# A change to a kernel

A Trainium2 kernel in raw Bass for eight cores. Each change is traced through the code before it is run; then its result is given, and at the end why.

## The inputs

From the reference program:

~~~python
D_MODEL = 1024
BATCH = 4
SEQ = 8192
DEPTH = 1
MIX_WIDTH = D_MODEL
ATTN_WIDTH = MIX_WIDTH // 2
SSM_WIDTH = MIX_WIDTH - ATTN_WIDTH
HEAD_DIM = 64
N_HEADS = ATTN_WIDTH // HEAD_DIM
DILATED_BRANCHES = ((128, 1), (512, 4), (2048, 16))
BLOCK = 128
SSM_GROUP = 16
N_SSM_GROUPS = SSM_WIDTH // SSM_GROUP
STATE_DIM = 64
D_FF = 2816
IN_WIDTH = 3 * ATTN_WIDTH + SSM_WIDTH
NORM_EPS = 1e-6
DT_MIN = 1e-3
DT_MAX = 1e-1
def setup_inputs(seed: int = 0) -> dict:
    key = jax.random.key(seed)
    ks = jax.random.split(key, 24)
    f32 = jnp.float32
    L = DEPTH
    def nrm(k, shape, scale):
        return jax.random.normal(k, shape, f32) * scale
    def gain(k):
        return 1.0 + 0.05 * jax.random.normal(k, (L, D_MODEL), f32)
    n_idx = jnp.arange(STATE_DIM, dtype=f32)
    a_re = -0.5 + 0.01 * jax.random.normal(ks[9], (L, N_SSM_GROUPS, STATE_DIM), f32)
    a_im = math.pi * n_idx + 0.01 * jax.random.normal(ks[10], (L, N_SSM_GROUPS, STATE_DIM), f32)
    log_dt = jax.random.uniform(ks[11], (L, N_SSM_GROUPS), f32,
                                math.log(DT_MIN), math.log(DT_MAX))
    return {
        "x": jax.random.normal(ks[0], (BATCH, SEQ, D_MODEL), f32),
        "ffn1_pre_g": gain(ks[1]),
        "ffn1_w_in": nrm(ks[2], (L, D_MODEL, 2 * D_FF), D_MODEL ** -0.5),
        "ffn1_w_out": nrm(ks[3], (L, D_FF, D_MODEL), D_FF ** -0.5),
        "ffn1_post_g": gain(ks[4]),
        "mix_pre_g": gain(ks[5]),
        "w_mix_in": nrm(ks[6], (L, D_MODEL, IN_WIDTH), D_MODEL ** -0.5),
        "a_re": a_re,
        "a_im": a_im,
        "log_dt": log_dt,
        "b_re": nrm(ks[12], (L, N_SSM_GROUPS, STATE_DIM, SSM_GROUP), (2 * SSM_GROUP) ** -0.5),
        "b_im": nrm(ks[13], (L, N_SSM_GROUPS, STATE_DIM, SSM_GROUP), (2 * SSM_GROUP) ** -0.5),
        "c_re": nrm(ks[14], (L, N_SSM_GROUPS, SSM_GROUP, STATE_DIM), (2 * STATE_DIM) ** -0.5),
        "c_im": nrm(ks[15], (L, N_SSM_GROUPS, SSM_GROUP, STATE_DIM), (2 * STATE_DIM) ** -0.5),
        "d_skip": nrm(ks[16], (L, SSM_WIDTH), 1.0),
        "w_glu": nrm(ks[17], (L, SSM_WIDTH, SSM_WIDTH), SSM_WIDTH ** -0.5),
        "b_glu": nrm(ks[18], (L, SSM_WIDTH), 0.01),
        "w_mix_out": nrm(ks[19], (L, MIX_WIDTH, D_MODEL), MIX_WIDTH ** -0.5),
        "mix_post_g": gain(ks[20]),
        "ffn2_pre_g": gain(ks[21]),
        "ffn2_w_in": nrm(ks[22], (L, D_MODEL, 2 * D_FF), D_MODEL ** -0.5),
        "ffn2_w_out": nrm(ks[23], (L, D_FF, D_MODEL), D_FF ** -0.5),
        "ffn2_post_g": gain(ks[7]),
    }
~~~

## The kernel

This version passes the check below. Parts that the changes do not touch are left out, as marked.

~~~python
import numpy as np
from contextlib import ExitStack
import concourse.bass as bass
import concourse.mybir as mybir
from concourse.bass_utils import run_bass_kernel_spmd
F32 = mybir.dt.float32
BF16 = mybir.dt.bfloat16
AF = mybir.ActivationFunctionType
ALU = mybir.AluOpType
D = 1024
DFF = 2816
NF = DFF // 128
SEQ = 8192
HALF = 4096
T = 512
NT_ALL = SEQ // T
NT_OWN = HALF // T
EPS = 1e-6
NCORES = 8
# ... lines 20 to 23 left out
def dview(t, c0, nchunks, t0, ntok):
    return t[c0 * 128:(c0 + nchunks) * 128, t0:t0 + ntok].rearrange("(c p) t -> p c t", p=128)
def build():
    nc = bass.Bass("TRN2", target_bir_lowering=False)
    def ext(name, shape, dt=F32):
        return nc.dram_tensor(name, shape, dt, kind="ExternalInput").ap()
    def internal(name, shape, dt):
        return nc.dram_tensor(name, shape, dt, kind="Internal").ap()
    xT = ext("xT", [D, SEQ])
    gains = ext("gains", [128, 48])
    w1_in = ext("ffn1_w_in", [D, 2 * DFF])
    w1_out = ext("ffn1_w_out", [DFF, D])
    w2_in = ext("ffn2_w_in", [D, 2 * DFF])
    w2_out = ext("ffn2_w_out", [DFF, D])
# ... lines 38 to 45 stand in the diff
    ssm_v_d = ext("ssm_v", [128, 16])
    swap_d = ext("swapm", [128, 128])
    w_glu = ext("w_glu", [512, 512])
    sel_d = ext("sel", [128, 64 * 128])
    selT_d = ext("selT", [128, 64 * 128])
    cmask_d = ext("cmask", [128, 128])
    dstk_d = ext("dstk", [128, 32])
    w_mix_out = ext("w_mix_out", [D, D])
# ... lines 54 to 59 stand in the diff
        def sem(name):
            return gs.enter_context(nc.semaphore(name))
        ones = nc.alloc_sbuf_tensor("ones", [128, 128], BF16)
        gsb = nc.alloc_sbuf_tensor("gsb", [128, 48], F32)
        ghalf = nc.alloc_sbuf_tensor("ghalf", [128, 48], F32)
        s_ones, s_gsb, s_ghalf = sem("s_ones"), sem("s_gsb"), sem("s_ghalf")
        def gcol(tile_, gi, c):
            return tile_[:, gi * 8 + c:gi * 8 + c + 1]
# ... lines 68 to 79 left out
        def ffn_phase(nm, src, tiles, w_in, w_out, g_pre, g_post, store_x, next_g, store_h):
            n = len(tiles)
            nstore = [sum(1 for t in tiles[:i] if t[1] is not None) for i in range(n + 1)]
            with ExitStack() as st:
                def S(name, shape, dt):
                    return st.enter_context(nc.sbuf_tensor(nm + name, shape, dt))
                def PS(name):
                    return st.enter_context(nc.psum_tensor(nm + name, [128, T], F32))
# ... lines 88 to 105 left out
                s_win = [[sem("%s_win%d%d" % (nm, h, b)) for b in range(NB)] for h in range(2)]
                s_wout = [sem("%s_wout%d" % (nm, b)) for b in range(2)]
                s_x, s_xacc, s_st = sem(nm + "_x"), sem(nm + "_xacc"), sem(nm + "_st")
                s_sth = [sem("%s_sth%d" % (nm, i)) for i in range(2)]
                pe_g, pe_u, pe_y = sem(nm + "_pe_g"), sem(nm + "_pe_u"), sem(nm + "_pe_y")
                pe_sa, pe_sb = sem(nm + "_pe_sa"), sem(nm + "_pe_sb")
                act_g, act_y = sem(nm + "_act_g"), sem(nm + "_act_y")
                act_ra, act_rb = sem(nm + "_act_ra"), sem(nm + "_act_rb")
                dve_m, dve_qa, dve_qb = sem(nm + "_dve_m"), sem(nm + "_dve_qa"), sem(nm + "_dve_qb")
                dve_rc, dve_n, dve_r, dve_h = sem(nm + "_dve_rc"), sem(nm + "_dve_n"), sem(nm + "_dve_r"), sem(nm + "_dve_h")
# ... lines 116 to 134 left out
                def engines(block):
                    @block.gpsimd
                    def _(e):
                        wv = w_in.rearrange("(k p) f -> p k f", p=128)
                        for b in range(NB):
                            for h in range(2):
                                c0 = h * DFF + b * fb
# ... lines 142 to 362 left out
        def ssm_persist(st):
            def S(name, shape, dt):
                return st.enter_context(nc.sbuf_tensor("s2" + name, shape, dt))
# ... lines 366 to 370 left out
        def inproj_phase(W):
# ... lines 372 to 374 left out
            with ExitStack() as st:
                def S(name, shape, dt):
                    return st.enter_context(nc.sbuf_tensor("ip" + name, shape, dt))
                def PS(name):
                    return st.enter_context(nc.psum_tensor("ip" + name, [128, T], F32))
                wmi = S("w", [128, 8, 2048], BF16)
                hin = [S("h%d" % i, [128, 8, T], BF16) for i in range(2)]
                stg = [S("stg%d" % i, [128, 16, T], BF16) for i in range(2)]
                pp = [PS("p%d" % i) for i in range(4)]
# ... lines 384 to 400 left out
                s_w = [sem("ip_w%d" % b) for b in range(4)]
                s_h = [sem("ip_h%d" % i) for i in range(2)]
                s_st = [sem("ip_st%d" % i) for i in range(2)]
                s_par, s_idb = sem("ip_par"), sem("ip_idb")
                pe_p = sem("ip_pe_p")
                act_p, dve_p = sem("ip_act_p"), sem("ip_dve_p")
                g_dve, g_act, g_pe, g_bd = sem("g_dve"), sem("g_act"), sem("g_pe"), sem("g_bd")
                are, aim, ldt = prm[:, 0:32], prm[:, 32:64], prm[:, 64:96]
                dt_, lr, li, mag, angs, angc, m_, t1, t2, t3, wr, wi = [t[:] for t in tmpv]
                K0 = 7
                params = [(sv, ssm_v_d), (W["swp"], swap_d), (idf, ident_d), (prm, ssm_a_d),
                          (bab, ssm_b_d.rearrange("p (a g c) -> p a g c", a=2, g=32)),
# ... lines 413 to 418 stand in the diff
                PER = 5
                CH = {}
                def pw(k):
                    return POWr[:, K0 + k, :], POWi[:, K0 + k, :]
                def gen_dve(e):
                    cnt = 0
                    def go(ins):
                        nonlocal cnt
                        cnt += 1
                        ins.then_inc(g_dve, 1)
                        e.wait_ge(g_dve, cnt)
                    def tt(o, a, b, op):
# ... lines 431 to 578 left out
                def gen_act(e):
                    e.wait_ge(s_par, 16 * len(params))
                    e.activation(out=dt_, in_=ldt, func=AF.Exp).then_inc(g_act, 1)
# ... lines 582 to 584 left out
                    e.activation(out=mag, in_=lr, func=AF.Exp).then_inc(g_act, 1)
# ... lines 586 to 589 left out
                    for g in range(32):
                        yield
                        e.wait_ge(g_pe, g + 1)
                        e.activation(out=Bdec[:, g, :], in_=psF[:, 0:128], func=AF.Copy).then_inc(g_bd, 1)
# ... lines 594 to 622 left out
                def engines(block):
                    @block.gpsimd
                    def _(e):
# ... lines 626 to 628 left out
                        for b in range(4):
                            e.dma_start(out=wmi[:, :, b * 512:(b + 1) * 512], in_=wv[:, :, b * 512:(b + 1) * 512]).then_inc(s_w[b], 16)
                        e.wait_ge(s_idb, 32)
                    @block.sync
                    def _(e):
                        for t, d in params:
                            e.dma_start(out=t[:], in_=d).then_inc(s_par, 16)
                        for ti in range(NT_ALL):
                            if ti >= 2:
                                e.wait_ge(pe_p, first[ti - 1])
                            e.dma_start(out=hin[ti % 2][:], in_=dview(h2T, 0, 8, ti * T, T)).then_inc(s_h[ti % 2], 16)
                    @block.vector
                    def _(e):
                        gen = gen_dve(e)
                        m = 0
                        for ti in range(NT_ALL):
                            sl = ti % 2
                            for cc in range(c_lo(ti), 16):
# ... lines 647 to 653 stand in the diff
                                    else:
                                        e.tensor_copy(out=stg[sl][:, cc, :], in_=pp[m % 4][:]).then_inc(dve_p, 1)
                                m += 1
                                advance(gen, PER)
                        advance(gen, 1 << 30)
                    @block.scalar
                    def _(e):
                        gen = gen_act(e)
                        m = 0
                        for ti in range(NT_ALL):
                            sl = ti % 2
                            for cc in range(c_lo(ti), 16):
# ... lines 666 to 672 stand in the diff
                                    else:
                                        e.activation(out=stg[sl][:, cc, :], in_=pp[m % 4][:], func=AF.Copy).then_inc(act_p, 1)
                                m += 1
# ... lines 676 to 686 stand in the diff
                        m = 0
                        for ti in range(NT_ALL):
                            sl = ti % 2
                            e.wait_ge(s_h[sl], 16 * (ti // 2 + 1))
                            for cc in range(c_lo(ti), 16):
                                if m >= 4:
# ... lines 693 to 700 stand in the diff
                        advance(gen, 1 << 30)
# ... lines 702 to 876 stand in the diff
            with ExitStack() as st:
                def S(name, shape, dt):
                    return st.enter_context(nc.sbuf_tensor("s2" + name, shape, dt))
                def PS(name):
                    return st.enter_context(nc.psum_tensor("s2" + name, [128, T], F32))
                sel = S("sel", [128, 64, 128], BF16)
# ... lines 883 to 887 left out
                uT = S("uT", [128, SEQ], BF16)
# ... lines 889 to 895 left out
                s_sel, s_u, s_so = sem("s2_sel"), sem("s2_u"), sem("s2_so")
                pe_a, pe_y = sem("s2_pe_a"), sem("s2_pe_y")
                act_v, dve_v = sem("s2_act_v"), sem("s2_dve_v")
                act_y, dve_y = sem("s2_act_y"), sem("s2_dve_y")
                dve_R, dve_t = sem("s2_dve_R"), sem("s2_dve_t")
                act_g, dve_g, pe_g = sem("s2_act_g"), sem("s2_dve_g"), sem("s2_pe_g")
# ... lines 902 to 934 left out
                def engines(block):
# ... lines 936 to 946 left out
                    def _(e):
# ... lines 948 to 954 left out
                        for q in range(4):
                            e.wait_ge(s_u, 16 * (q + 1))
                            for pr in range(4):
                                for m, kind, ab, hf, i in items(q, pr):
# ... lines 959 to 962 left out
                                    if kind == "U":
                                        for s_ in range(8):
                                            ins = e.matmul(pt[:], lhsT=sel[:, gm * 8 + s_, :], rhs=uv[:, hf * 8:(hf + 1) * 8, s_, :], start=(s_ == 0), stop=(s_ == 7))
# ... lines 966 to 1095 left out
        def outproj_phase():
            with ExitStack() as st:
                def S(name, shape, dt):
                    return st.enter_context(nc.sbuf_tensor("op" + name, shape, dt))
# ... lines 1100 to 1117 left out
                def engines(block):
# ... lines 1119 to 1124 left out
                    def _(e):
                        for ti in range(NT_OWN):
                            sl = ti % 2
# ... lines 1128 to 1134 left out
                    def _(e):
                        for b in range(2):
                            e.wait_ge(s_w[b], 16)
                        for ti in range(NT_OWN):
                            sl = ti % 2
                            e.wait_ge(s_c[sl], 16 * (ti // 2 + 1))
                            for j in range(8):
# ... lines 1142 to 1144 left out
                                for k in range(8):
                                    ins = e.matmul(pY[m % 2][:], lhsT=wmo[:, k, j * 128:(j + 1) * 128], rhs=cin[sl][:, k, :], start=(k == 0), stop=(k == 7))
                                ins.then_inc(pe_y, 1)
# ... lines 1148 to 1150 left out
                            for c in range(8):
                                ins = e.matmul(pS[:], lhsT=ones[:], rhs=sq[:, c, :], start=(c == 0), stop=(c == 7))
                            ins.then_inc(pe_s, 1)
                    @block.scalar
                    def _(e):
                        for ti in range(NT_OWN):
                            for j in range(8):
# ... lines 1158 to 1161 left out
                                e.activation(out=ysb[:, j, :], in_=pY[m % 2][:], func=AF.Copy).then_inc(act_y, 1)
                            e.wait_ge(act_y, 8 * (ti + 1))
                            e.activation(out=sq[:], in_=ysb[:], func=AF.Square).then_inc(act_q, 1)
                            e.wait_ge(pe_s, ti + 1)
                            e.activation(out=rstd[:], in_=pS[:], func=AF.Sqrt, bias=EPS, scale=1.0 / D).then_inc(act_r, 1)
                            e.wait_ge(dve_o, 8 * (ti + 1))
                            e.dma_start(out=dview(x2T, 0, 8, ti * T, T), in_=xin[ti % 2][:]).then_inc(s_st[ti % 2], 16)
                        for sl in range(2):
                            e.wait_ge(s_st[sl], 16 * (NT_OWN // 2))
                    @block.vector
                    def _(e):
                        for ti in range(NT_OWN):
                            sl = ti % 2
                            e.wait_ge(act_r, ti + 1)
                            e.reciprocal(out=rstd[:], in_=rstd[:]).then_inc(dve_r, 1)
                            e.wait_ge(dve_r, ti + 1)
                            e.wait_ge(s_x[sl], 16 * (ti // 2 + 1))
                            for c in range(8):
# ... lines 1180 to 1182 left out
                                e.tensor_tensor(out=xin[sl][:, c, :], in0=xin[sl][:, c, :], in1=ysb[:, c, :], op=ALU.add).then_inc(dve_o, 1)
        dve_g2 = sem("s2_dve_rtmp")
# ... lines 1185 to 1200 left out
def make_inputs(inputs):
    x = np.asarray(inputs["x"], dtype=np.float32)
    g = np.zeros((128, 48), np.float32)
    for i, k in enumerate(["ffn1_pre_g", "ffn1_post_g", "mix_pre_g", "mix_post_g", "ffn2_pre_g", "ffn2_post_g"]):
        g[:, i * 8:(i + 1) * 8] = np.asarray(inputs[k], np.float32)[0].reshape(8, 128).T
    common = {
        "gains": g,
        "ffn1_w_in": np.ascontiguousarray(inputs["ffn1_w_in"][0], dtype=np.float32),
        "ffn1_w_out": np.ascontiguousarray(inputs["ffn1_w_out"][0], dtype=np.float32),
# ... lines 1210 to 1227 stand in the diff
    a_re = np.asarray(inputs["a_re"], f32)[0]
    a_im = np.asarray(inputs["a_im"], f32)[0]
    ldt = np.asarray(inputs["log_dt"], f32)[0]
    ssm_a = np.zeros((128, 96), f32)
    ssm_a[:, 0:32] = np.tile(a_re.T, (2, 1))
    ssm_a[:, 32:64] = np.tile(a_im.T, (2, 1))
# ... lines 1234 to 1236 left out
    ssm_b = np.stack([np.concatenate([b_re, b_im], 0), np.concatenate([b_im, b_re], 0)], axis=1)
    c_re = np.asarray(inputs["c_re"], f32)[0].transpose(2, 0, 1)
    c_im = np.asarray(inputs["c_im"], f32)[0].transpose(2, 0, 1)
    ssm_c = np.stack([np.concatenate([c_re, c_im], 0), np.concatenate([c_im, c_re], 0)], axis=1)
# ... lines 1241 to 1249 left out
    dstk = np.zeros((128, 32), f32)
    for g_ in range(32):
        dstk[:, g_] = dsk[16 * g_ + cc_]
    common.update({"sel": selm.reshape(128, -1), "selT": selTm.reshape(128, -1), "cmask": cmask, "dstk": dstk})
    ssm_v = np.zeros((128, 16), f32)
    ssm_v[:, 0:4] = np.asarray(inputs["d_skip"], f32)[0].reshape(4, 128).T
    ssm_v[:, 4:8] = np.asarray(inputs["b_glu"], f32)[0].reshape(4, 128).T
    ssm_v[:64, 8] = 1.0
    ssm_v[64:, 8] = -1.0
    ssm_v[:, 9] = -ssm_v[:, 8]
    swapm = np.zeros((128, 128), f32)
    swapm[np.arange(128), (np.arange(128) + 64) % 128] = 1.0
    common.update({"ssm_a": ssm_a, "ssm_b": np.ascontiguousarray(ssm_b.reshape(128, -1)),
# ... lines 1263 to 1269 stand in the diff
        xt = np.zeros((D, SEQ), np.float32)
        if hf == 0:
            xt[:, HALF:] = x[b, :HALF].T
        else:
# ... lines 1274 to 1280 stand in the diff
    nc = build()
    in_maps = make_inputs(inputs)
    res = run_bass_kernel_spmd(nc, in_maps, core_ids=list(range(NCORES)))
    out = np.zeros((4, SEQ, D), np.float32)
    for c in range(NCORES):
        b, hf = c // 2, c % 2
        out[b, hf * HALF:(hf + 1) * HALF] = res.results[c]["outT"].T
    return out
~~~

## The check

Each version is built for the chip and then run in the instruction-level simulator with its race detector on. The run must end, and the outputs must be finite and agree with the reference within bounds. A version can fail by a data race, a semaphore race, a deadlock, NaN or inf, wrong values, a read of memory that it has not written, or a refusal by the build. The simulator fills memory that was never written with NaN and refuses most reads of bytes that still belong to an earlier tile.

## Change 1, to the kernel above

~~~diff
--- before.py
+++ after.py
@@ -38,8 +38,7 @@
     outT = nc.dram_tensor("outT", [D, HALF], F32, kind="ExternalOutput").ap()
     w_mix_in = ext("w_mix_in", [D, 2048])
     ident_d = ext("ident", [128, 128])
-    atab_d = ext("atab", [128, 24 * 256])
-    btab_d = ext("btab", [128, 24 * 128])
+    base_d = ext("base", [128, 512])
     ssm_a_d = ext("ssm_a", [128, 96])
     ssm_b_d = ext("ssm_b", [128, 2 * 32 * 16])
     ssm_c_d = ext("ssm_c", [128, 2 * 32 * 16])
@@ -54,6 +53,8 @@
     x1T = internal("x1T", [D, HALF], F32)
     qkvuT = internal("qkvuT", [2048, SEQ], BF16)
     catT = internal("catT", [D, HALF], BF16)
+    vtokd = internal("vtokd", [4, SEQ - 2048, 128], BF16)
+    rdT = internal("rdT", [8, HALF], F32)
     x2T = internal("x2T", [D, HALF], F32)
     h2T = internal("h2T", [D, SEQ], BF16)
     with ExitStack() as gs:
@@ -413,6 +414,8 @@
                           (cab, ssm_c_d.rearrange("p (a g c) -> p a g c", a=2, g=32)), (cmask, cmask_d), (dstk, dstk_d)]
                 def c_lo(ti):
                     return 0 if ti >= NT_OWN else (4 if ti >= 4 else 12)
+                def landed(ti):
+                    return sum(1 if t < 4 else 6 for t in range(ti % 2, ti + 1, 2))
                 first = [0]
                 for ti in range(NT_ALL):
                     first.append(first[-1] + 16 - c_lo(ti))
@@ -647,7 +650,7 @@
                                 if m % 2 == 1:
                                     e.wait_ge(pe_p, m + 1)
                                     if ti >= 2:
-                                        e.wait_ge(s_st[sl], 16 * (ti // 2))
+                                        e.wait_ge(s_st[sl], 16 * landed(ti - 2))
                                     if cc >= 12:
                                         e.tensor_copy(out=stg[sl][:, cc, :].rearrange("p (s j) -> p s j", s=8),
                                                       in_=pp[m % 4][:].rearrange("p (j s) -> p s j", s=8)).then_inc(dve_p, 1)
@@ -666,7 +669,7 @@
                                 if m % 2 == 0:
                                     e.wait_ge(pe_p, m + 1)
                                     if ti >= 2:
-                                        e.wait_ge(s_st[sl], 16 * (ti // 2))
+                                        e.wait_ge(s_st[sl], 16 * landed(ti - 2))
                                     if cc >= 12:
                                         e.activation(out=stg[sl][:, cc, :].rearrange("p (s j) -> p s j", s=8),
                                                      in_=pp[m % 4][:].rearrange("p (j s) -> p s j", s=8), func=AF.Copy).then_inc(act_p, 1)
@@ -676,11 +679,16 @@
                                 advance(gen, PER)
                             e.wait_ge(act_p, first[ti + 1] // 2)
                             e.wait_ge(dve_p, first[ti + 1] // 2)
-                            e.dma_start(out=dview(qkvuT, c_lo(ti), 16 - c_lo(ti), ti * T, T),
-                                        in_=stg[sl][:, c_lo(ti):16, :]).then_inc(s_st[sl], 16)
+                            if ti >= 4:
+                                e.dma_start(out=dview(qkvuT, c_lo(ti), 8 - c_lo(ti), ti * T, T),
+                                            in_=stg[sl][:, c_lo(ti):8, :]).then_inc(s_st[sl], 16)
+                                for hp in range(4):
+                                    e.dma_start(out=vtokd[hp, ti * T - 2048:ti * T - 2048 + T, :].rearrange("(a p) c -> p a c", p=128),
+                                                in_=stg[sl][:, 8:12, hp * 128:(hp + 1) * 128]).then_inc(s_st[sl], 16)
+                            e.dma_start(out=dview(qkvuT, 12, 4, ti * T, T), in_=stg[sl][:, 12:16, :]).then_inc(s_st[sl], 16)
                         advance(gen, 1 << 30)
-                        e.wait_ge(s_st[0], 16 * 8)
-                        e.wait_ge(s_st[1], 16 * 8)
+                        e.wait_ge(s_st[0], 16 * landed(14))
+                        e.wait_ge(s_st[1], 16 * landed(15))
                     @block.tensor
                     def _(e):
                         gen = gen_pe(e)
@@ -693,8 +701,11 @@
                                     e.wait_ge(act_p if m % 2 == 0 else dve_p, (m - 4) // 2 + 1)
                                 e.wait_ge(s_w[cc // 4], 16)
                                 for k in range(8):
-                                    ins = e.matmul(pp[m % 4][:], lhsT=wmi[:, k, cc * 128:(cc + 1) * 128], rhs=hin[sl][:, k, :],
-                                                   start=(k == 0), stop=(k == 7))
+                                    if 8 <= cc < 12:
+                                        lhsT, rhs = hin[sl][:, k, (cc - 8) * 128:(cc - 7) * 128], wmi[:, k, 1024:1536]
+                                    else:
+                                        lhsT, rhs = wmi[:, k, cc * 128:(cc + 1) * 128], hin[sl][:, k, :]
+                                    ins = e.matmul(pp[m % 4][:], lhsT=lhsT, rhs=rhs, start=(k == 0), stop=(k == 7))
                                 ins.then_inc(pe_p, 1)
                                 m += 1
                                 advance(gen, PER)
@@ -702,175 +713,224 @@
         def attn_phase():
             KW = SEQ - 2048
             BR = (1, 4, 16)
+            NU = 192
             with ExitStack() as st:
                 def S(name, shape, dt):
                     return st.enter_context(nc.sbuf_tensor("at" + name, shape, dt))
                 ident = S("ident", [128, 128], BF16)
-                atab = S("atab", [128, 24, 2, 128], F32)
-                btab = S("btab", [128, 24, 128], F32)
-                qT = S("qT", [128, HALF], BF16)
-                kT = S("kT", [128, KW], BF16)
-                vT = S("vT", [128, KW], BF16)
-                vtok = S("vtok", [128, 48, 2, 128], BF16)
-                acc = S("acc", [128, 2, HALF], F32)
-                sb = [S("sb%d" % i, [128, 2, 128], F32) for i in range(3)]
-                pT = [S("pT%d" % i, [128, 2, 128], BF16) for i in range(3)]
-                rd = S("rd", [128, T], F32)
-                ao = S("ao", [128, HALF], BF16)
-                psS = [st.enter_context(nc.psum_tensor("ats%d" % i, [128, 4, 128], F32)) for i in range(3)]
+                base = S("base", [128, 512], F32)
+                tab = [S("tab%d" % i, [128, 512], BF16) for i in range(3)]
+                qz = [[S("q%d%d" % (h, i), [128, HALF], BF16) for i in range(2)] for h in range(2)]
+                kT = [S("k%d" % i, [128, KW], BF16) for i in range(2)]
+                vt = [S("v%d" % i, [128, 48, 256], BF16) for i in range(2)]
+                acc = [S("acc%d" % i, [128, HALF], F32) for i in range(3)]
+                pT = [S("p%d" % i, [128, 1024], BF16) for i in range(3)]
+                den = S("den", [128, 32], F32)
+                rd = S("rd", [128, HALF // 2], F32)
+                psS = [st.enter_context(nc.psum_tensor("ats%d" % i, [128, 1024], F32)) for i in range(3)]
                 psO = [st.enter_context(nc.psum_tensor("ato%d" % i, [128, 512], F32)) for i in range(2)]
-                psT = [st.enter_context(nc.psum_tensor("att%d" % i, [128, 8, 128], BF16)) for i in range(2)]
-                s_c, s_id, s_vo = sem("at_c"), sem("at_id"), sem("at_vo")
-                s_q, s_k, s_v, s_ao = sem("at_q"), sem("at_k"), sem("at_v"), sem("at_ao")
-                pe_t, pe_s, pe_o = sem("at_pe_t"), sem("at_pe_s"), sem("at_pe_o")
-                act_t, act_e = sem("at_act_t"), sem("at_act_e")
-                dve_t, dve_b, dve_a, dve_z = sem("at_dve_t"), sem("at_dve_b"), sem("at_dve_a"), sem("at_dve_z")
-                LAG = 2
-                def blocks(d):
-                    return [(h2, r_, n_) for h2 in range(2) for r_ in range(d) for n_ in range(16 // d, 48 // d)]
+                s_id = sem("at_id")
+                s_base = sem("at_base")
+                s_q = [sem("at_q%d" % i) for i in range(2)]
+                s_k = [sem("at_k%d" % i) for i in range(2)]
+                s_v = [sem("at_v%d" % i) for i in range(2)]
+                s_dn, s_rw, s_rb = sem("at_dn"), sem("at_rw"), sem("at_rb")
+                s_ao = [sem("at_ao%d" % i) for i in range(3)]
+                z_dve, z_pool = sem("at_z_dve"), sem("at_z_pool")
+                pe_s, pe_o, act_e = sem("at_pe_s"), sem("at_pe_o"), sem("at_act_e")
+                dve_a, dve_rc, dve_z = sem("at_dve_a"), sem("at_dve_rc"), sem("at_dve_z")
+                dve_t = sem("at_dve_t")
+                units = []
+                for hp in range(4):
+                    for br, d in enumerate(BR):
+                        for h2 in range(2):
+                            if d == 16:
+                                units += [(hp, br, h2, (2 * v, 2 * v + 1), 1) for v in range(8)]
+                            else:
+                                units += [(hp, br, h2, (r,), n) for r in range(d) for n in range(16 // d, 48 // d, 4)]
+                def parts(res):
+                    if len(res) == 1:
+                        r = res[0]
+                        return [(r, 0, 0, 0, 2), (r, 1, 256, 1, 2), (r, 2, 512, 2, 2), (r, 3, 768, 3, 1), (r, -1, 896, 0, 1)]
+                    out = []
+                    for x, r in enumerate(res):
+                        out += [(r, 0, 512 * x, 0, 2), (r, 1, 512 * x + 256, 1, 1), (r, -1, 512 * x + 384, 0, 1)]
+                    return out
+                def slope8(g):
+                    h = (g // 6) * 2 + g % 2
+                    return 8.0 * 2.0 ** -(h + 1) * BR[(g // 2) % 3]
+                def last_unit(j):
+                    return (j // 2) * 48 + 32 + (j % 2) * 8 + 7
+                def rows_of(j):
+                    return slice(64, 128) if j % 2 == 0 else slice(0, 64)
+                def loads(nv):
+                    return sum((1, 4, 3)[k % 3] for k in range(nv % 2, nv + 1, 2))
                 @nc_block(nc)
                 def engines(block):
                     @block.gpsimd
                     def _(e):
                         e.dma_start(out=ident[:], in_=ident_d).then_inc(s_id, 16)
-                        e.memset(vtok[:, :, 0, 64:128], 1.0).then_inc(s_vo, 1)
-                        e.memset(vtok[:, :, 1, 0:64], 1.0).then_inc(s_vo, 1)
+                        for sl in range(2):
+                            e.memset(vt[sl][:, :, 0:64], 1.0).then_inc(z_pool, 1)
+                            e.memset(vt[sl][:, :, 192:256], 1.0).then_inc(z_pool, 1)
+                        for j in range(8):
+                            rows = rows_of(j)
+                            dr = 0 if j % 2 == 0 else 64
+                            e.wait_ge(dve_a, last_unit(j) + 1)
+                            if j >= 1:
+                                e.wait_ge(s_rw, 16 * j)
+                            e.dma_start(out=den[:], in_=acc[j % 3][dr:dr + 1, :].rearrange("o (p c) -> o p c", p=128)).then_inc(s_dn, 16)
+                            e.wait_ge(dve_rc, j + 1)
+                            e.dma_start(out=rdT[j:j + 1, :].rearrange("o (p c) -> (o p) c", p=128), in_=den[:]).then_inc(s_rw, 16)
+                            e.wait_ge(s_rw, 16 * (j + 1))
+                            for hf in range(2):
+                                if j >= 1 or hf:
+                                    e.wait_ge(dve_z, 2 * j + hf)
+                                e.dma_start(out=rd[rows, :], in_=rdT[j:j + 1, hf * 2048:hf * 2048 + 2048].to_broadcast([64, 2048])).then_inc(s_rb, 16)
+                            e.wait_ge(dve_z, 2 * (j + 1))
+                            e.dma_start(out=catT[j * 64:j * 64 + 64, :], in_=acc[j % 3][rows, :]).then_inc(s_ao[j % 3], 16)
+                        for sl in range(3):
+                            e.wait_ge(s_ao[sl], 16 * len(range(sl, 8, 3)))
                     @block.sync
                     def _(e):
-                        e.dma_start(out=atab[:], in_=atab_d.rearrange("p (a b c) -> p a b c", a=24, b=2)).then_inc(s_c, 16)
-                        e.dma_start(out=btab[:], in_=btab_d.rearrange("p (a c) -> p a c", a=24)).then_inc(s_c, 16)
-                        for hp in range(4):
-                            if hp >= 1:
-                                e.wait_ge(pe_s, 192 * hp)
-                            e.dma_start(out=qT[:], in_=qkvuT[hp * 128:(hp + 1) * 128, HALF:SEQ]).then_inc(s_q, 16)
-                            e.dma_start(out=kT[:], in_=qkvuT[512 + hp * 128:512 + (hp + 1) * 128, 2048:SEQ]).then_inc(s_k, 16)
-                            if hp >= 1:
-                                e.wait_ge(pe_t, 36 * hp)
-                            e.dma_start(out=vT[:], in_=qkvuT[1024 + hp * 128:1024 + (hp + 1) * 128, 2048:SEQ]).then_inc(s_v, 16)
+                        def load_qk(hp):
+                            sl = hp % 2
+                            if hp >= 2:
+                                e.wait_ge(pe_s, 48 * (hp - 1))
+                            e.dma_start(out=kT[sl][:], in_=qkvuT[512 + hp * 128:512 + (hp + 1) * 128, 2048:SEQ]).then_inc(s_k[sl], 16)
+                            for h2 in range(2):
+                                e.dma_start(out=qz[h2][sl][h2 * 64:h2 * 64 + 64, :],
+                                            in_=qkvuT[hp * 128 + h2 * 64:hp * 128 + h2 * 64 + 64, HALF:SEQ]).then_inc(s_q[sl], 16)
+                        e.dma_start(out=base[:], in_=base_d).then_inc(s_base, 16)
+                        load_qk(0)
+                        for nv in range(12):
+                            hp, d = nv // 3, BR[nv % 3]
+                            if nv >= 2:
+                                e.wait_ge(pe_o, 16 * (nv - 1))
+                            src = vtokd[hp].rearrange("(n p r) c -> n r p c", n=48 // d, r=d)
+                            if d == 4:
+                                for r in range(d):
+                                    e.dma_start(out=vt[nv % 2][:, r:45 + r:d, 64:192], in_=src[:, r].rearrange("n p c -> p n c")).then_inc(s_v[nv % 2], 16)
+                            elif d == 16:
+                                for n in range(3):
+                                    e.dma_start(out=vt[nv % 2][:, 16 * n:16 * n + 16, 64:192], in_=src[n].rearrange("r p c -> p r c")).then_inc(s_v[nv % 2], 16)
+                            else:
+                                e.dma_start(out=vt[nv % 2][:, :, 64:192], in_=src[:, 0].rearrange("n p c -> p n c")).then_inc(s_v[nv % 2], 16)
+                            if nv % 3 == 1 and hp + 1 < 4:
+                                load_qk(hp + 1)
                     @block.tensor
                     def _(e):
-                        e.wait_ge(s_id, 16)
-                        nb = 0
-                        for hp in range(4):
-                            for br, d in enumerate(BR):
-                                nblk = 48 // d
-                                e.wait_ge(s_v, 16 * (hp + 1))
-                                for g4 in range(12):
-                                    gi = (hp * 3 + br) * 12 + g4
-                                    if gi >= 2:
-                                        e.wait_ge(act_t if g4 % 2 == 0 else dve_t, 2 * ((gi - 2) // 2 + 1))
-                                    for j in range(4):
-                                        blk = g4 * 4 + j
-                                        s0 = blk // nblk + d * 128 * (blk % nblk)
-                                        ins = e.transpose(psT[g4 % 2][:, j, :], vT[:, s0:s0 + 127 * d + 1:d], ident[:])
-                                    ins.then_inc(pe_t, 1)
-                                e.wait_ge(s_q, 16 * (hp + 1))
-                                e.wait_ge(s_k, 16 * (hp + 1))
-                                bl = blocks(d)
-                                for idx in range(len(bl) + LAG):
-                                    if idx < len(bl):
-                                        h2, r_, n_ = bl[idx]
-                                        g = nb + idx
-                                        rows = slice(h2 * 64, h2 * 64 + 64)
-                                        qb = r_ + d * 128 * n_ - 2048
-                                        if g >= 3:
-                                            e.wait_ge(dve_b, g - 2)
-                                        for hh in range(2):
-                                            k0 = r_ + d * 128 * (n_ - 1 + hh)
-                                            ins = e.matmul(psS[g % 3][:, hh, :], lhsT=kT[rows, k0:k0 + 127 * d + 1:d],
-                                                           rhs=qT[rows, qb:qb + 127 * d + 1:d], start=True, stop=True)
-                                        ins.then_inc(pe_s, 1)
-                                    if idx >= LAG:
-                                        h2, r_, n_ = bl[idx - LAG]
-                                        g = nb + idx - LAG
-                                        if idx == LAG:
-                                            e.wait_ge(s_vo, 2)
-                                            e.wait_ge(act_t, 12 * (hp * 3 + br + 1))
-                                            e.wait_ge(dve_t, 12 * (hp * 3 + br + 1))
-                                        e.wait_ge(act_e, g + 1)
-                                        if g >= 2:
-                                            e.wait_ge(dve_a, g - 1)
-                                        for hh in range(2):
-                                            ins = e.matmul(psO[g % 2][:, 0:128], lhsT=vtok[:, r_ * nblk + n_ - 1 + hh, h2, :], rhs=pT[g % 3][:, hh, :],
-                                                           start=(hh == 0), stop=(hh == 1))
-                                        ins.then_inc(pe_o, 1)
-                                nb += len(bl)
+                        def scores(u):
+                            hp, br, h2, res, n0 = units[u]
+                            d, sl = BR[br], hp % 2
+                            if u >= 3:
+                                e.wait_ge(act_e, u - 2)
+                            if u == 0:
+                                e.wait_ge(s_id, 16)
+                                e.wait_ge(z_dve, 2)
+                            if u == 48:
+                                e.wait_ge(z_dve, 4)
+                            if u % 48 == 0:
+                                e.wait_ge(s_k[sl], 16 * (hp // 2 + 1))
+                                e.wait_ge(s_q[sl], 32 * (hp // 2 + 1))
+                            if u % 8 == 0:
+                                e.wait_ge(dve_t, u // 8 + 1)
+                            tb = tab[u // 8 % 3][:]
+                            cp = bass.AP(tb.tensor, tb.offset, [list(tb.ap[0]), [0, 2], [1, 256]])
+                            ps = parts(res)
+                            for bank in range(2):
+                                edge = len(res) == 2 or (bank == 1 and n0 == 16 // d)
+                                e.matmul(psS[u % 3][:, bank * 512:bank * 512 + 512], lhsT=ident[:], rhs=tb if edge else cp,
+                                         start=True, stop=False, skip_group_check=True)
+                                mine = [p for p in ps if p[2] // 512 == bank]
+                                for p in mine:
+                                    r, kb, c0, qi, nq = p
+                                    k0 = r + d * 128 * (n0 + kb)
+                                    q0 = r + d * 128 * (n0 + qi) - 2048
+                                    w = nq * 128
+                                    ins = e.matmul(psS[u % 3][:, c0:c0 + w], lhsT=kT[sl][:, k0:k0 + 127 * d + 1:d],
+                                                   rhs=qz[h2][sl][:, q0:q0 + (w - 1) * d + 1:d], start=False, stop=p is mine[-1], skip_group_check=True)
+                            ins.then_inc(pe_s, 1)
+                        def values(u):
+                            hp, br, h2, res, n0 = units[u]
+                            d, nv = BR[br], hp * 3 + br
+                            e.wait_ge(act_e, u + 1)
+                            if u >= 2:
+                                e.wait_ge(dve_a, u - 1)
+                            if u == 0:
+                                e.wait_ge(z_pool, 4)
+                            if u % 16 == 0:
+                                e.wait_ge(s_v[nv % 2], 16 * loads(nv))
+                            ps = parts(res)
+                            for i, (r, kb, c0, qi, nq) in enumerate(ps):
+                                o0 = qi * 128 + (256 * (c0 // 512) if len(res) == 2 else 0)
+                                w = nq * 128
+                                ins = e.matmul(psO[u % 2][:, o0:o0 + w], lhsT=vt[nv % 2][:, (n0 + kb) * d + r, h2 * 128:h2 * 128 + 128], rhs=pT[u % 3][:, c0:c0 + w],
+                                               start=(i == 0), stop=(i == len(ps) - 1), skip_group_check=True)
+                            ins.then_inc(pe_o, 1)
+                        LAG = 2
+                        for u in range(NU + LAG):
+                            if u < NU:
+                                scores(u)
+                            if u >= LAG:
+                                values(u - LAG)
                     @block.scalar
                     def _(e):
-                        nb = 0
-                        for hp in range(4):
-                            for br, d in enumerate(BR):
-                                e.wait_ge(s_vo, 2)
-                                for g4 in range(0, 12, 2):
-                                    e.wait_ge(pe_t, (hp * 3 + br) * 12 + g4 + 1)
-                                    if g4 == 0 and nb:
-                                        e.wait_ge(pe_o, nb)
-                                    e.activation(out=vtok[:, g4 * 4:g4 * 4 + 4, 0, 0:64], in_=psT[0][:, 0:4, 0:64], func=AF.Copy).then_inc(act_t, 1)
-                                    e.activation(out=vtok[:, g4 * 4:g4 * 4 + 4, 1, 64:128], in_=psT[0][:, 0:4, 64:128], func=AF.Copy).then_inc(act_t, 1)
-                                for g in range(nb, nb + 64):
-                                    e.wait_ge(dve_b, g + 1)
-                                    if g >= 3:
-                                        e.wait_ge(pe_o, g - 2)
-                                    e.activation(out=pT[g % 3][:], in_=sb[g % 3][:], func=AF.Exp, scale=0.125).then_inc(act_e, 1)
-                                nb += 64
-                            e.wait_ge(dve_z, 32 * (hp + 1))
-                            e.dma_start(out=catT[hp * 128:(hp + 1) * 128, :], in_=ao[:]).then_inc(s_ao, 16)
-                        e.wait_ge(s_ao, 64)
+                        for u in range(NU):
+                            e.wait_ge(pe_s, u + 1)
+                            if u >= 3:
+                                e.wait_ge(pe_o, u - 2)
+                            e.activation(out=pT[u % 3][:], in_=psS[u % 3][:], func=AF.Exp, scale=0.125).then_inc(act_e, 1)
                     @block.vector
                     def _(e):
-                        e.wait_ge(s_c, 32)
-                        nb = 0
-                        nz = 0
-                        for hp in range(4):
-                            for br, d in enumerate(BR):
-                                e.wait_ge(s_vo, 2)
-                                for g4 in range(1, 12, 2):
-                                    e.wait_ge(pe_t, (hp * 3 + br) * 12 + g4 + 1)
-                                    if g4 == 1 and nb:
-                                        e.wait_ge(pe_o, nb)
-                                    e.tensor_copy(out=vtok[:, g4 * 4:g4 * 4 + 4, 0, 0:64], in_=psT[1][:, 0:4, 0:64]).then_inc(dve_t, 1)
-                                    e.tensor_copy(out=vtok[:, g4 * 4:g4 * 4 + 4, 1, 64:128], in_=psT[1][:, 0:4, 64:128]).then_inc(dve_t, 1)
-                                bl = blocks(d)
-                                for idx in range(len(bl) + LAG):
-                                    if idx < len(bl):
-                                        h2, r_, n_ = bl[idx]
-                                        g = nb + idx
-                                        tix = (hp * 2 + h2) * 3 + br
-                                        e.wait_ge(pe_s, g + 1)
-                                        if g >= 3:
-                                            e.wait_ge(act_e, g - 2)
-                                        if n_ == 16 // d:
-                                            e.tensor_tensor(out=sb[g % 3][:, 0, :], in0=psS[g % 3][:, 0, :], in1=btab[:, tix, :], op=ALU.add)
-                                            e.tensor_tensor(out=sb[g % 3][:, 1, :], in0=psS[g % 3][:, 1, :], in1=atab[:, tix, 1, :], op=ALU.add).then_inc(dve_b, 1)
-                                        else:
-                                            e.tensor_tensor(out=sb[g % 3][:], in0=psS[g % 3][:, 0:2, :], in1=atab[:, tix, :, :], op=ALU.add).then_inc(dve_b, 1)
-                                    if idx >= LAG:
-                                        h2, r_, n_ = bl[idx - LAG]
-                                        g = nb + idx - LAG
-                                        qb = r_ + d * 128 * n_ - 2048
-                                        e.wait_ge(pe_o, g + 1)
-                                        if g >= 1:
-                                            e.wait_ge(dve_a, g)
-                                        a = acc[:, h2, qb:qb + 127 * d + 1:d]
-                                        if br == 0:
-                                            e.tensor_copy(out=a, in_=psO[g % 2][:, 0:128]).then_inc(dve_a, 1)
-                                        else:
-                                            e.tensor_tensor(out=a, in0=a, in1=psO[g % 2][:, 0:128], op=ALU.add).then_inc(dve_a, 1)
-                                nb += len(bl)
-                            e.wait_ge(dve_a, nb)
-                            if hp >= 1:
-                                e.wait_ge(s_ao, 16 * hp)
-                            for tt in range(NT_OWN):
-                                ts_ = slice(tt * T, (tt + 1) * T)
-                                if nz:
-                                    e.wait_ge(dve_z, nz)
-                                e.reciprocal(out=rd[0:64, :], in_=acc[64:128, 0, ts_]).then_inc(dve_z, 1)
-                                e.wait_ge(dve_z, nz + 1)
-                                e.tensor_tensor(out=ao[0:64, ts_], in0=acc[0:64, 0, ts_], in1=rd[0:64, :], op=ALU.mult).then_inc(dve_z, 1)
-                                e.reciprocal(out=rd[64:128, :], in_=acc[0:64, 1, ts_]).then_inc(dve_z, 1)
-                                e.wait_ge(dve_z, nz + 3)
-                                e.tensor_tensor(out=ao[64:128, ts_], in0=acc[64:128, 1, ts_], in1=rd[64:128, :], op=ALU.mult).then_inc(dve_z, 1)
-                                nz += 4
+                        for sl in range(2):
+                            e.memset(qz[0][sl][64:128, :], 0.0).then_inc(z_dve, 1)
+                            e.memset(qz[1][sl][0:64, :], 0.0).then_inc(z_dve, 1)
+                        e.wait_ge(s_base, 16)
+                        def table(g):
+                            e.tensor_scalar(out=tab[g % 3][:], in0=base[:], scalar1=slope8(g), scalar2=None, op0=ALU.mult).then_inc(dve_t, 1)
+                        table(0)
+                        table(1)
+                        todo = {}
+                        for j in range(8):
+                            todo[last_unit(j) + 3] = (j, 0)
+                            todo[last_unit(j) + 8] = (j, 1)
+                            todo[last_unit(j) + 12] = (j, 2)
+                        def norm(j, step):
+                            rows = rows_of(j)
+                            if step == 0:
+                                e.wait_ge(s_dn, 16 * (j + 1))
+                                e.reciprocal(out=den[:], in_=den[:]).then_inc(dve_rc, 1)
+                            else:
+                                hf = step - 1
+                                a = acc[j % 3][rows, hf * 2048:hf * 2048 + 2048]
+                                e.wait_ge(s_rb, 16 * (2 * j + hf + 1))
+                                e.tensor_tensor(out=a, in0=a, in1=rd[rows, :], op=ALU.mult).then_inc(dve_z, 1)
+                        for u in range(NU + 12):
+                            if u < NU:
+                                hp, br, h2, res, n0 = units[u]
+                                d, j = BR[br], 2 * hp + h2
+                                e.wait_ge(pe_o, u + 1)
+                                if u % 8 == 0 and br == 0 and j >= 3:
+                                    e.wait_ge(s_ao[j % 3], 16 * (j // 3))
+                                if u % 8 == 0 and br >= 1:
+                                    e.wait_ge(dve_a, u)
+                                if d == 16:
+                                    a = acc[j % 3][:].rearrange("p (i r) -> p r i", r=16)[:, res[0]:res[0] + 2, :]
+                                    o = psO[u % 2][:].rearrange("p (r i) -> p r i", r=2)
+                                else:
+                                    q0 = res[0] + d * 128 * n0 - 2048
+                                    a = acc[j % 3][:, q0:q0 + 511 * d + 1:d]
+                                    o = psO[u % 2][:]
+                                if br == 0:
+                                    e.tensor_copy(out=a, in_=o).then_inc(dve_a, 1)
+                                else:
+                                    e.tensor_tensor(out=a, in0=a, in1=o, op=ALU.add).then_inc(dve_a, 1)
+                                if u % 8 == 0 and u // 8 + 2 < NU // 8:
+                                    e.wait_ge(pe_s, u)
+                                    table(u // 8 + 2)
+                            if u in todo:
+                                norm(*todo[u])
         def ssm_phase(W):
             sv, swp, idf, idb, wglu = W["sv"], W["swp"], W["idf"], W["idb"], W["wglu"]
             Bdec, Cdec, Toep, PR8, SPI8 = W["Bdec"], W["Cdec"], W["Toep"], W["PR8"], W["SPI8"]
@@ -1210,18 +1270,13 @@
         "ffn2_w_in": np.ascontiguousarray(inputs["ffn2_w_in"][0], dtype=np.float32),
         "ffn2_w_out": np.ascontiguousarray(inputs["ffn2_w_out"][0], dtype=np.float32),
     }
-    slopes = 2.0 ** (-8.0 * np.arange(1, 9) / 8.0)
     cc = np.arange(128)[:, None]
     ii = np.arange(128)[None, :]
-    atab = np.zeros((128, 24, 2, 128), np.float32)
-    for h in range(8):
-        for br, d in enumerate((1, 4, 16)):
-            for hh in range(2):
-                steps = 128 + ii - (hh * 128 + cc)
-                valid = (steps >= 0) & (steps <= 128)
-                atab[:, h * 3 + br, hh, :] = np.where(valid, -slopes[h] * d * steps * 8.0, -240000.0)
-    btab_first = np.full((128, 24, 128), -240000.0, np.float32)
-    btab_second = np.ascontiguousarray(atab[:, :, 0, :])
+    far = -float(2 ** 23)
+    own = np.where(ii >= cc, -(ii - cc), far).astype(np.float32)
+    before = np.where(ii <= cc, -(128 + ii - cc), far).astype(np.float32)
+    base_second = np.concatenate([own, before, own, before], axis=1)
+    base_first = np.concatenate([own, before, own, np.full((128, 128), far, np.float32)], axis=1)
     common["w_mix_in"] = np.ascontiguousarray(inputs["w_mix_in"][0], dtype=np.float32)
     common["ident"] = np.eye(128, dtype=np.float32)
     f32 = np.float32
@@ -1263,7 +1318,6 @@
                    "ssm_c": np.ascontiguousarray(ssm_c.reshape(128, -1)), "ssm_v": ssm_v, "swapm": swapm,
                    "w_glu": np.ascontiguousarray(inputs["w_glu"][0], dtype=f32)})
     common["w_mix_out"] = np.ascontiguousarray(inputs["w_mix_out"][0], dtype=np.float32)
-    common["atab"] = atab.reshape(128, -1)
     in_maps = []
     for c in range(NCORES):
         b, hf = c // 2, c % 2
@@ -1274,7 +1328,7 @@
             xt[:, :] = x[b].T
         m = dict(common)
         m["xT"] = xt
-        m["btab"] = (btab_first if hf == 0 else btab_second).reshape(128, -1)
+        m["base"] = base_first if hf == 0 else base_second
         in_maps.append(m)
     return in_maps
 def kernel(**inputs):
~~~

### Trace

1. Hunks in order.
   - Inputs: `atab`/`btab` become `base` [128,512]. DRAM `vtokd` [4,6144,128] BF16 and `rdT` [8,4096] F32 are added.
   - In-projection: `landed(ti)` is added, and the `s_st` waits of vector and scalar use it. The scalar stores split into K/Q, four V stores and U. For `8 <= cc < 12` the matmul swaps its operands.
   - Attention is rewritten: 192 units; `psS` 3 x 2 banks and `psO` 2 x 1 bank; slots `tab`(3), `qz`, `kT`, `vt`(2), `acc`(3), `pT`(3), `den`, `rd`; new semaphores.
   - Host: `base_first`/`base_second` replace the tables.

2. In-projection stores. `landed` counts 1 for t<4, else 6. For ti>=4 the stores are 1 (Q/K) + 4 (V) + 1 (U) = 6; for ti<4 only U is stored. At ti=6 the wait is 16*landed(4) = 16*(1+1+6) = 128, which is every store of tiles 0, 2 and 4. At the end, landed(14) = 2+36 = 38. This closes by count.

3. V with swapped operands. Tokens `(cc-8)*128` are stationary and `wmi[:, k, 1024:1536]` is moving, giving [128 tokens, 512 channels] in one bank. All 512 columns lie in weight block 2, and `s_w[cc // 4]` is `s_w[2]`. The store puts token chunk a of `stg[:, 8 + a]` at row a*128+p of `vtokd`. The layout is consistent.

4. Space. `psS` takes 3*4096 B and `psO` 2*2048 B per partition: 16 KiB, exactly eight banks. In SBUF the phase holds 256+2048+3072+32768+24576+49152+49152+6144+128+8192 = 175,488 B. The tensors of `ssm_persist` are in left-out lines, so the total cannot be formed.

5. Score mathematics. Unit (r, n0), d=1: key block 0 serves queries 0 and 1 at columns 0:256 as own, before; key block 3 is at 768 (own); key block -1 is at 896 (before). That matches `base`. The far quarter is used only through `edge` at `n0 == 16 // d`. The bias matmul starts each bank over all 512 columns, so the later `start=False` matmuls add, as the Trainium skill's PSUM page states for set bits. Distances up to 128 times a power of two are exact in BF16. Far times the smallest slope8, 1/32, is -262144; exp of an eighth of that is 0, finite.

6. Values. The first matmul has `start=True` on columns 0:256 and clears the bank's bits. The matmul on 128:384 adds on 128:256 and overwrites 256:384, and the others follow the same rule. For h2=0, `vt` columns 0:64 are ones, so rows 0:64 hold the denominator and 64:128 the values; `rows_of` and `dr` agree.

7. Slot reuse. `scores(u)` waits `act_e` u-2, so unit u-3 has left `psS`. Scalar waits `pe_o` u-2 before rewriting `pT`. `values(u)` waits `dve_a` u-1. `table(g+2)` waits `pe_s` 8g, after group g-1 has read that slot. `load_qk(2)` waits `pe_s` 48. V load nv waits `pe_o` 16*(nv-1), and `loads(2)` = 1+3 = 4 matches branches 1 and 16. `acc[j % 3]` is reused after `s_ao` 16*(j//3). These all close.

8. `vt` ones. Pool writes columns 0:64 and 192:256 while the DMA writes 64:192. The bytes are disjoint, and PE waits `z_pool` 4 and `s_v`.

9. Normalisation: does the vector queue's order agree with Pool's? Pool handles one j at a time: den DMA (`s_dn`), wait `dve_rc`, `rdT` write, rd half 0, wait `dve_z` 2j+1, rd half 1, wait `dve_z` 2(j+1), store; only then j+1. Vector has steps 0, 1 and 2 at `last_unit(j) + 3`, `+ 8` and `+ 12`.
   - `last_unit(0)` = 32+7 = 39, so the steps for j=0 are at u = 42, 47 and 51.
   - `last_unit(1)` = 32+8+7 = 47, so the steps for j=1 are at u = 50, 55 and 59.
   Thus `norm(1, 0)` at u=50 stands before `norm(0, 2)` at u=51.

10. Run it. At u=42 vector waits `s_dn` 16, which Pool's j=0 DMA supplies after `dve_a` 40; the reciprocal sets `dve_rc` to 1. Pool writes `rdT` and loads half 0. At u=47 vector gets `s_rb` 16 and multiplies, so `dve_z` is 1. Pool loads half 1 and stops at `e.wait_ge(dve_z, 2 * (j + 1))`, which needs 2.
    At u=50 vector runs its accumulate, then `e.wait_ge(s_dn, 16 * (j + 1))` with j=1, needing 32. `s_dn` is 16. The second den DMA follows Pool's `dve_z` 2 wait in program order, and the second `dve_z` increment for j=0 is at u=51, behind vector's present wait.

11. Could another increment break the cycle? `s_dn` is incremented only by the den DMA and `dve_z` only by the multiply in `norm`, once per call. Each engine issues its own stream in order and a wait blocks what follows, so vector never reaches u=51 and Pool never reaches j=1. PE then stalls on `dve_a` (51 reached, unit 53 needs 52) and scalar behind it.

12. Is anything met earlier? The den copy pairs [1,128,32] with [128,32], equal in elements; the Trainium skill does not say that shapes must match, and the printed lines show no refusal. The rd waits and den reuse (`s_rw`) before u=50 are ordered.

13. Weighing: the cycle in steps 9 to 11 depends on no timing; it arises from two fixed instruction orders on the first pair of heads. The space total and the shape pairing are only possibilities. The run is expected to stop with Pool waiting for `dve_z` 2 and vector waiting for `s_dn` 32.

Verdict before the run: it deadlocks (chance of passing: 3 in 100).

### Result

The version deadlocked.

~~~text
DeadlockException: Deadlock detected!
simulate(): machine quiescent with 5 timeline(s) still parked — deadlock:
  Core 0: PL waits for DVE, DVE waits for PL.
  Core 0: PL is stuck at I-18815 (EventSemaphore, just before kernel.py:791): at_dve_z (Sem173) is 1 and must be >= 2. DVE I-22729 (TensorTensor, kernel.py:908) would add 1, but comes 5 instructions after I-22724, where DVE is stuck; 14 more instructions would add to it.
  Core 0: DVE is stuck at I-22724 (EventSemaphore, just before kernel.py:903): at_dn (Sem160) is 16 and must be >= 32. PL I-18819 (DMACopy, kernel.py:782) would add 16, but comes 4 instructions after I-18815, where PL is stuck; 6 more instructions would add to it.
  Core 0: PE is stuck at I-19831 (EventSemaphore, just before kernel.py:868): at_dve_a (Sem171) is 51 and must be >= 52. DVE I-22727 (TensorCopy, kernel.py:926) would add 1, but comes 3 instructions after I-22724, where DVE is stuck; 140 more instructions would add to it.
  Core 0: SP is stuck at I-18933 (EventSemaphore, just before kernel.py:816): at_pe_o (Sem169) is 53 and must be >= 64. PE I-19836 (Matmult, kernel.py:868) would add 1, but comes 5 instructions after I-19831, where PE is stuck; 138 more instructions would add to it.
  Core 0: ACT is stuck at I-22183 (EventSemaphore, just before kernel.py:883): at_pe_s (Sem168) is 56 and must be >= 57. PE I-19845 (Matmult, kernel.py:851) would add 1, but comes 14 instructions after I-19831, where PE is stuck; 135 more instructions would add to it.
~~~

## Trying a fix

Steps 9 to 11 found it: Pool holds at at_dve_z 1, needing 2, and vector at at_dn 16, needing 32. The `norm` schedule must put step 2 of pair member j before step 0 of j + 1, which can come 11 units after `last_unit(j)`; `+ 10` supplies that.

~~~diff
--- before.py
+++ after.py
@@ -896,5 +896,5 @@
                             todo[last_unit(j) + 3] = (j, 0)
                             todo[last_unit(j) + 8] = (j, 1)
-                            todo[last_unit(j) + 12] = (j, 2)
+                            todo[last_unit(j) + 10] = (j, 2)
                         def norm(j, step):
                             rows = rows_of(j)
~~~

Steps for j=0 now fall at 42, 47 and 49, before j=1 starts at 50, and the odd-to-even gap is 40 units, so vector follows Pool's order for all eight heads. No two keys of `todo` coincide, the last is 201 inside `NU + 12`, and `s_ao[0]` is reached before unit 56. Counts and space do not change. The remaining risk is a race or wrong value in the rewritten attention, or in later phases, that the deadlock hid. Chance of passing: 84 in 100.

The patched version passed the check.

The run confirms that one changed offset ends the deadlock and that the rest of change 1 passes the check; the patched version was not run on a chip. The patch cures the fault: vector now issues step 2 of the even head before step 0 of the odd one, which is the order that Pool needs, and every wait stays. It gives up two units of slack before step 2, which now stands one unit ahead of unit 50. By the code, raising step 0 from `+ 3` to `+ 5` would also do: 52 follows 51.

## Why change 1 failed

The rule comes from the code and the message: a wait blocks the rest of its engine's stream, so when two engines hand work back and forth, their two instruction orders and their waits must together form no cycle. Taking the items in the same order, each finished before the next begins, is one way to ensure that. Before the change Pool had no part in the normalisation: vector issued each reciprocal and multiply itself, in one stream. A chip would hang too; the Trainium skill's page on debugging hangs names unsatisfiable semaphore waits as a usual cause.

The trace in hindsight. Steps 9 to 11 decided it, and they hold. The message also bears out step 11's count for PE on `dve_a`; it does not print the unit numbers, which come from the code. Recounted: the 175,488 B, `landed(4)` = 8 stores (128), `landed(14)` = 38, `loads(2)` = 4 and the -262144 all hold.

Step 4 left the space total open because part of `ssm_persist` is not printed, and step 12 left the shape pairing of the `den` copy open. The simulation got past the build and the first such copy, and the patched version keeps both, so neither doubt was a fault for this check.

To carry over. When a change hands work back and forth between two in-order engines and one of them interleaves the steps of successive items at fixed offsets, lay both orders side by side for two neighbouring items with the smallest spacing, here 8 units, and check that no step of the later item precedes a step the other engine needs before it can start that item.
